# A change to a kernel

A Trainium2 kernel in Tile. Each change is traced through the code before it is run; then its result is given, and at the end why.

## The inputs

From the reference program:

~~~python
D_MODEL = 1024
BATCH = 1
SEQ = 256
DEPTH = 2
DN_HEADS = 4
DN_DK = 128
DN_DV = 128
DN_CONV = 4
DN_CHUNK = 64
DN_WIDTH = DN_HEADS * DN_DV
POOL_WINDOWS = (2, 4, 8, 16)
POOL_GROUP = 128
POOL_WIDTH = POOL_GROUP * len(POOL_WINDOWS)
SA_HEADS = 4
SA_HEAD_DIM = 128
SA_WIDTH = SA_HEADS * SA_HEAD_DIM
IDX_HEADS = 4
IDX_DIM = 64
TOPK_MAX = 256
Q_BLOCK = 128
ROPE_THETA = 10000.0
NORM_EPS = 1e-6
N_BRANCH = 3
BRANCH_WIDTH = 512
SPLIT_SIZES = (DN_WIDTH, DN_WIDTH, DN_WIDTH, DN_WIDTH, DN_HEADS, DN_HEADS,
               POOL_WIDTH, POOL_WIDTH,
               SA_WIDTH, SA_WIDTH, SA_WIDTH, SA_WIDTH, IDX_HEADS * IDX_DIM, IDX_DIM, IDX_HEADS,
               N_BRANCH * D_MODEL)
IN_WIDTH = sum(SPLIT_SIZES)
HEAD_DIM = 64
H_SB = 4
H_FOX = 4
H_MLA = 4
H_DIL = 4
N_HEADS_OUT = H_SB + H_FOX + H_MLA + H_DIL
D_MIX = N_HEADS_OUT * HEAD_DIM
MLA_Q_LORA = 256
MLA_KV_LORA = 128
MLA_NOPE = 64
MLA_ROPE = 32
MLA_V = HEAD_DIM
N_BR = len(DIL_BRANCHES)
N_GROUPS = 4
def setup_inputs(seed=0):
    out = dict(first_inputs(seed))
    for name, value in second_inputs(seed + 1).items():
        if name != "x":
            out[name + "_2"] = value
    return out
def setup_inputs(seed=0):
    import zlib
    import numpy as np
    out = dict(_drawn_inputs(seed))
    spreads = {}
    factors = {'gate_b': 7.077,
     'dn_onorm': 4.514,
     'q_norm': 8.0,
     'k_norm': 8.0,
     'b_forget_2': 8.0,
     'g_cq_2': 8.0,
     'g_ckv_2': 8.0,
     'g_head_2': 5.798,
     'b_group_2': 8.0,
     'b_expert_2': 6.697}
    for name, (base, spread) in spreads.items():
        noise = np.random.default_rng([zlib.crc32(name.encode()), seed]).standard_normal(out[name].shape)
        drawn = base * np.exp(spread * noise) if base else spread * noise
        out[name] = jnp.asarray(drawn.astype(out[name].dtype))
    for name, factor in factors.items():
        out[name] = (out[name] * factor).astype(out[name].dtype)
    return out
~~~

## The kernel

This version passes the check below. Parts that the changes do not touch are left out, as marked.

~~~python
import math
from contextlib import ExitStack, contextmanager
from itertools import chain, cycle
import numpy as np
import concourse.bass as bass
import concourse.tile as tile
from concourse import mybir
F32 = mybir.dt.float32
F32R = mybir.dt.float32r
BF16 = mybir.dt.bfloat16
I32 = mybir.dt.int32
AF = mybir.ActivationFunctionType
OP = mybir.AluOpType
AX = mybir.AxisListType
PSUM = bass.MemoryType.PSUM
T = 256
D = 1024
DEPTH = 2
NEG = -1.0e30
MARK = -3.0e38
SLOTS = 64
NE = 16
ALPHA = (2.0 * DEPTH) ** 0.25
THETA = 10000.0
TOPK = 64
MAGIC = 1597463007.0
AHEAD = 2
ASIDE = ("qc", "kc")
LOG_EXP = "natural_log_exp_and_others"
EXP_TANH = "exp_and_others"
SILU_K = 4
HOLD = 7
HOLD_AT = -1
FULL_A = (1, 5)
LO_G = (1, 3, 5)
WR = 4
WM = 3
WE = 14
WC = 4
RING = 5
OUT_ORDER = (0, 1, 4, 5, 6, 7, 2, 3)
ONE = dict(w4=14, w4s=2, w2=4, w2n=11, w2s=1, w1=14, w1n=13, w1s=3, hi=3, lo=3, j=1)
ONE_P = dict(pd=3, p=2, pn=3)
TWO = dict(w4=18, w4b=5, w2=4, w2a=6, w2b=6, w1=2, w1a=6, w1b=4, wo=4, hi=3, lo=3)
MIX_P = dict(pd=2, p=1, pa=2, pb=3)
MOE_P = dict(p=4, pacc=4)
SLOTS_W = [("w4", 8)] * 18 + [("w4b", 8)] * 5 + [("w2", 4)] * 4 + [("w2b", 4)] * 6 + [("ring", 8)] * RING
SLOTS_1 = [("wo", 8)] * 2 + [("hi", 8), ("lo", 8)] + [("w1", 2)] * 2 + [("w1a", 2)] * 6 + [("w1b", 2)] * 2 + [("w2a", 4)] * 5 + [("x", 8)] * 2
FIRST, SOON = 37, [4, 5, 6, 7]
def _rope(half):
    j = np.arange(half, dtype=np.float32)
    inv = (np.float32(THETA) ** (-(j / np.float32(half)))).astype(np.float32)
    ang = np.arange(T, dtype=np.float32)[:, None] * inv[None, :]
    c, s = np.cos(ang), np.sin(ang)
    lay = lambda a: a.reshape(2, 128, 2 * half).transpose(1, 0, 2).reshape(128, 4 * half)
    return lay(np.concatenate([c, c], 1)), lay(np.concatenate([-s, s], 1))
# ... lines 57 to 113 left out
_FO, _FC, _BO, _BC, _BANDA, _BANDB = _consts()
_PV = {}
_W1 = {}
_W2 = {}
def _lay_t(w):
    k, n = w.shape
    return list(w.reshape(k // 128, 128, n // 128, 128).transpose(2, 1, 0, 3).reshape(n // 128, 128, k))
def _lay_n(w, kk):
    k, n = w.shape
    c = w.reshape(k // 128, 128, n).transpose(1, 0, 2)
    return [c[:, i:i + kk].reshape(128, -1) for i in range(0, k // 128, kk)]
def _pieces(groups, index):
    out = []
    for name, ps in groups:
        index[name] = (len(out), [p.shape[1] for p in ps])
        for p in ps:
            if p.shape[1] < 1024:
                p = np.concatenate([p, np.zeros((128, 1024 - p.shape[1]), p.dtype)], 1)
            out.append(p)
    return np.stack(out)
def _first_pieces(start, n):
    widths = {i0 + j: w for i0, ws in _W1.values() for j, w in enumerate(ws)}
    return [(i, widths[i]) for i in range(start, start + n)]
def arrays(inputs):
    cols = []
    def add(name, a):
        a = np.asarray(a).reshape(-1, 128)
        _PV[name] = (sum(c.shape[0] for c in cols), a.shape[0])
        cols.append(a)
# ... lines 143 to 155 left out
    p1, p2 = [], []
# ... lines 157 to 195 left out
class K:
    def __init__(self, tc, ctx, I, out, stop=None):
        self.tc, self.nc, self.I, self.out, self.stop = tc, tc.nc, I, out, stop
        nc, self.ctx = tc.nc, ctx
        pool = lambda name, bufs, **k: ctx.enter_context(tc.tile_pool(name=name, bufs=bufs, **k))
# ... lines 201 to 205 left out
        const = lambda name, n, dt=F32: self.cp.tile([128, n], dt, name=name)
        self.x = self.xp.tile([128, 2, D], F32, name="x")
        xin = I["x"][0].rearrange("(b p) d -> p b d", p=128)
        nf, nb, nv, nr = _FO["ca"][0], _BO["ident2"][0], _PV["norm_g0"][0], DEPTH * 24
        fc, bc, pv, rv = const("fc", nf), const("bc", nb, BF16), const("pv", nv), const("rv", nr)
        self.first = ctx.enter_context(ExitStack())
        op = self.first.enter_context(tc.tile_pool(name="onec", bufs=1))
        self.sm = self.first.enter_context(tc.tile_pool(name="small1", bufs=2))
        fc1 = op.tile([128, _FC.shape[1] - nf], F32, name="fc1")
        bc1 = op.tile([128, _BC.shape[1] - nb], BF16, name="bc1")
        pv1, rv1 = op.tile([128, I["pv"].shape[1] - nv], F32, name="pv1"), op.tile([128, DEPTH * 264], F32, name="rv1")
# ... lines 217 to 219 left out
        self.last = self.hold = None
        self.warmer = op.tile([128, 512], BF16, name="warmer")
# ... lines 222 to 240 left out
        self.bc = bc
# ... lines 242 to 250 left out
    def phase(self, name, bufs):
        with self.tc.tile_pool(name=name, bufs=1, reuse_waits="tile") as self.wp:
            self.bufs = bufs
            yield
    @contextmanager
    def banks(self, name, bufs):
        with self.tc.tile_pool(name=name, bufs=1, space=PSUM, reuse_waits="tile") as self.pp:
            self.pbufs, self.sub = bufs, ""
            yield
    def _t(self, tag, n, name, shape, dt):
        tag = tag + self.sub if tag + self.sub in self.bufs else tag
        t = self.wp.tile([128, n], dt, name=name, tag=tag, bufs=self.bufs[tag])
        if len(shape) < 2:
            return t
        t = t[:, :math.prod(shape)]
        letters = "abcd"[:len(shape)]
        return t.rearrange("p (%s) -> p %s" % (" ".join(letters), " ".join(letters)),
                           **dict(zip(letters[:-1], shape[:-1])))
    def w4(self, name, *shape, dt=F32):
        return self._t("w4", 1024, name, shape, dt)
    def w2(self, name, *shape, dt=F32):
        return self._t("w2", 512, name, shape, dt)
    def w1(self, name, *shape, dt=F32):
        return self._t("w1", 256, name, shape, dt)
    def big(self, name, n, dt=F32):
        ts = [self.w4(name, 4, T, dt=dt) for _ in range((n + 3) // 4)]
        return [ts[i // 4][:, i % 4] for i in range(n)]
    def s(self, name, *shape, bufs=2, dt=F32):
        return self.sm.tile([128] + list(shape), dt, name=name, bufs=bufs)
    def junk(self, n):
        return self.sm.tile([128, n], BF16, name="junk", tag="junk%d" % n + self.sub, bufs=1)
    def bank(self, tag=None):
        if tag is None:
            tag = "p" + self.sub if "p" + self.sub in self.pbufs else "p"
        return self.pp.tile([128, 512], F32, name=tag, tag=tag, bufs=self.pbufs[tag])
    def dbank(self):
        return self.bank("pd")
    def bank4(self):
        return self.bank().rearrange("p (h n) -> p h n", h=4)
    def mm(self, out, lhsT, rhs, start, stop):
        self.last = self.nc.tensor.matmul(out, lhsT, rhs, start=start, stop=stop, skip_group_check=True)
    def mm3(self, out, lhsT, rhs, start, stop):
        self.mm(out, lhsT[0], rhs[0], start, False)
        self.mm(out, lhsT[0], rhs[1], False, False)
        self.mm(out, lhsT[1], rhs[0], False, stop)
    def warm(self, n, tag=None):
        behind = self.last
        ps = self.bank(tag)[:, :self.warmer.shape[1]]
        for i in range(n):
            self.mm(ps, self.warmer[:, 0:128], self.warmer, True, True)
            if behind is not None:
                self.after(self.last, behind)
    def tr(self, out, in_):
        n = in_.shape[0]
        self.nc.tensor.transpose(out, in_, self.c["ident"][:n, :n])
    def seed(self, out, in_, first):
        self.nc.tensor.matmul(out, in_, self.c["ident"], start=first, stop=False, is_transpose=True,
                              skip_group_check=True)
    def load(self, src, n=1024):
        t = self.ring.tile([128, 1024], F32, name="w", tag="w")
        self.nc.sync.dma_start(t[:, :n], src)
        return t[:, :n]
    def split(self, a, hi, lo, eng=None):
        r = self.nc.scalar.copy(hi, a)
        (eng or self.nc.vector).tensor_tensor(lo, a, hi.bitcast(F32), op=OP.subtract)
        return r
    def piece(self, src, n, name, eng=None):
        w = self.early.pop(0) if self.early else self.load(src, n)
        hi = self.wp.tile([128, 1024], F32R, name="hi", tag="hi", bufs=self.bufs["hi"])[:, :n]
        lo = self.wp.tile([128, 1024], F32R, name="lo", tag="lo", bufs=self.bufs["hi"])[:, :n]
        r = self.split(w, hi, lo, eng or (self.nc.gpsimd if self.ahead > 0 or name in ASIDE else None))
        self.ahead -= 1
        if self.ahead == HOLD_AT and self.hold is not None:
            self.after(r, self.hold)
            self.hold = None
        return hi, lo
    def group(self, blk, l, name):
        if name in self.prepared:
            yield from self.prepared.pop(name)
            return
        i0, ns = (_W1 if blk == 1 else _W2)[name]
        for j, n in enumerate(ns):
            yield self.piece(self.I["p%d" % blk][l, i0 + j, :, :n], n, name)
    def proj_t(self, blk, l, name, act, use, per=1):
        kk = len(act[0])
        i, ps = 0, None
# ... lines 337 to 349 left out
    def proj_n(self, blk, l, name, act, n, use, extra=None):
        kk = len(act[0])
        k, g, ps = 0, 0, None
# ... lines 353 to 370 left out
    def rsqrt(self, dst, a):
        V = self.nc.vector
        sh = list(a.shape)
        t = self.sm.tile(sh, F32, name="rsq_t", tag="rsq_t" + self.sub)
        h = self.sm.tile(sh, F32, name="rsq_h", tag="rsq_h" + self.sub)
        V.tensor_scalar(dst.bitcast(I32), a.bitcast(I32), -0.5, MAGIC, op0=OP.mult, op1=OP.add)
        V.tensor_scalar(h, a, -0.5, None, op0=OP.mult)
        for _ in range(3):
            V.tensor_tensor(t, dst, dst, op=OP.mult)
            V.tensor_tensor(t, t, h, op=OP.mult)
            V.scalar_tensor_tensor(dst, t, 1.5, dst, op0=OP.add, op1=OP.mult)
    def power(self, dst, a, scale, eps):
        A = self.nc.scalar
        A.activation(dst, a, AF.Ln, scale=scale, bias=self.c[eps])
        return A.activation(dst, dst, AF.Exp, scale=-0.5)
    def rstd(self, dst, a, scale, eps):
        self.nc.vector.tensor_scalar(a, a, scale, eps, op0=OP.mult, op1=OP.add)
        self.rsqrt(dst, a)
    def softplus(self, dst, src, shape):
        nc = self.nc
        t = self.s("sp", *shape)
        nc.scalar.activation(t, src, AF.Abs)
        nc.scalar.activation(t, t, AF.Exp, scale=-1.0)
        nc.scalar.activation(t, t, AF.Ln, bias=1.0)
        nc.vector.scalar_tensor_tensor(dst, src, 0.0, t, op0=OP.max, op1=OP.add)
# ... lines 396 to 410 left out
    def after(self, a, b):
        self.tc.add_manual_dep(a.ins, b.ins.name, mybir.DependencyInfo(
            mybir.DependencyClass.NoSync, mybir.DependencyReason.DATA), reason="order")
    def preload(self, table, b):
        r = self.nc.scalar.preload_act_table_set(table)
        self.after(r, b)
        return r
    def transposed(self, src, name, scale=None, bias=None, keep=True, banks=(None,)):
        V, A, G = self.nc.vector, self.nc.scalar, self.nc.gpsimd
# ... lines 420 to 443 left out
    def rope(self, dst, src, cos, sin, half):
        V = self.nc.vector
        n = src.shape[1]
        bc = lambda a: a[:, None, :].to_broadcast([128, n, a.shape[1]])
        t = self.w2("ropet")[:, :n * 2 * half].rearrange("p (n d) -> p n d", n=n)
        V.tensor_tensor(t[:, :, :half], src[:, :, half:], bc(sin[:, :half]), op=OP.mult)
        V.tensor_tensor(t[:, :, half:], src[:, :, :half], bc(sin[:, half:]), op=OP.mult)
        V.tensor_tensor(dst, src, bc(cos), op=OP.mult)
        return t
    def softmax(self, ps, scale, dst):
        V = self.nc.vector
        mx = self.s("mx", 6, bufs=6)
        n = len(ps)
        for i, p in enumerate(ps):
            V.tensor_reduce(mx[:, i:i + 1], p, axis=AX.X, op=OP.max)
        m = mx[:, 0:1]
        if n == 2:
            V.tensor_tensor(m, m, mx[:, 1:2], op=OP.max)
        if isinstance(scale, float):
            V.tensor_scalar(mx[:, 2:3], m, -scale, None, op0=OP.mult)
        else:
            V.tensor_scalar(mx[:, 2:3], m, scale, -1.0, op0=OP.mult, op1=OP.mult)
        o = 0
        for i, p in enumerate(ps):
            w = p.shape[1]
            self.nc.scalar.activation(dst[:, o:o + w], p, AF.Exp, bias=mx[:, 2:3], scale=scale,
                                      accum_out=mx[:, 3 + i:4 + i])
            o += w
        if n == 2:
            V.tensor_tensor(mx[:, 3:4], mx[:, 3:4], mx[:, 4:5], op=OP.add)
        V.reciprocal(mx[:, 5:6], mx[:, 3:4])
        V.tensor_scalar(dst, dst, mx[:, 5:6], None, op0=OP.mult)
    def square(self, tb, hf, vector=False):
        if vector:
            a = self.x[:, tb, hf * 512:(hf + 1) * 512]
            self.nc.vector.scalar_tensor_tensor(self._t("j", 512, "junk", (), BF16), a, 1.0, a, op0=OP.mult, op1=OP.mult,
                                                accum_out=self.squares[:, hf, tb:tb + 1])
            return
        self.nc.scalar.activation(self._t("j", 512, "junk", (), BF16), self.x[:, tb, hf * 512:(hf + 1) * 512], AF.Square,
                                  accum_out=self.squares[:, hf, tb:tb + 1])
    def layer1(self, l):
        nc, I, c, b = self.nc, self.I, self.c, self.b
        V, A = nc.vector, nc.scalar
# ... lines 487 to 489 left out
        bank, bank4, w1, w2, w4, s = self.bank, self.bank4, self.w1, self.w2, self.w4, self.s
        tok = lambda i: slice(i * 128, (i + 1) * 128)
# ... lines 492 to 520 left out
        _, hT = self.transposed(h, "hT", pv["norm_g"], keep=False, banks=("p", "pn", "pd"))
        self.ahead = AHEAD if l else 2
        pt = lambda name, use, **k: self.proj_t(1, l, name, hT, use, **k)
# ... lines 524 to 543 left out
        def conv(g, i, ps):
            y = z[g][:, i]
            tap = lambda j: cw[:, j * 12 + g * 4 + i:j * 12 + g * 4 + i + 1]
            A.activation(y, ps, AF.Copy, scale=tap(3))
            for j in (2, 1, 0):
                d = 3 - j
                V.scalar_tensor_tensor(y[:, d:], ps[:, :T - d], tap(j), y[:, d:], op0=OP.mult, op1=OP.add)
        def silu2(dst, src, t):
            r = A.activation(t, src, AF.Tanh, scale=0.5)
            V.scalar_tensor_tensor(dst, t, 1.0, src, op0=OP.add, op1=OP.mult)
            return r
# ... lines 555 to 573 left out
        ps = bank()
# ... lines 575 to 594 left out
        self.after(A.activation(lk, sk, AF.Ln, bias=c["4e-6"]), table)
# ... lines 596 to 599 left out
        br, nkb, sv = s("br", 2, 4), s("nkb", 4), s("sv", 2, 4)
        V.tensor_tensor(br, beta, rk, op=OP.mult)
# ... lines 602 to 608 left out
        LT, LQ, AT, TT, TN = [], [], [], [], []
        for ch in range(2):
# ... lines 611 to 622 left out
            L = t4("L")
# ... lines 624 to 648 left out
        ps = bank()
# ... lines 650 to 654 left out
        def pairs(ps, lhsT, rhs):
            for h in range(4):
                for o in (up, down):
                    self.mm(ps[o, h], lhsT[o, h], rhs[o, h], True, True)
# ... lines 659 to 696 left out
        v0, S1, wT, v1, qs = t4("v0"), t4("S1"), t4("wT"), t4("v1"), t4("qs")
        ps = bank4()
# ... lines 699 to 701 left out
        ps = bank4()
# ... lines 703 to 705 left out
        ps = bank4()
# ... lines 707 to 709 left out
        ps = bank4()
# ... lines 711 to 714 left out
        ps = bank4()
# ... lines 716 to 719 left out
        on = [t4("on0"), t4("on1")]
# ... lines 721 to 764 left out
        for qb in range(2):
            S = 128 * (qb + 1)
# ... lines 767 to 781 left out
            V.tensor_tensor(sc[:, tok(qb)], sc[:, tok(qb)], b["causal"], op=OP.add)
# ... lines 783 to 799 left out
        for g in range(4):
# ... lines 801 to 803 left out
            A.activation(pls[g], ps[:, :T], AF.Copy, scale=hps[:, g:g + 1])
        zb = w4("zb", 4, T)
        pt("zb", lambda i, ps: silu2(zb[:, i], ps, w1("sz")))
        for g, t in enumerate(pls):
            V.tensor_tensor(t, t, zb[:, g], op=OP.mult)
            self.split(t, ob[0][:, g], ob[1][:, g])
# ... lines 810 to 814 left out
        def gates(n):
            gt[n] = self.big("gt", 8)
            def use(j, ps):
                r = A.activation(gt[n][j], ps, AF.Tanh, scale=0.5, bias=hgb[:, n * 8 + j:n * 8 + j + 1])
                if n == 0 and j == 7:
                    self.preload(LOG_EXP, r)
            pt("g%d" % n, use)
        def branch(n, br, last):
            act = ([br[0][:, j] for j in range(4)], [br[1][:, j] for j in range(4)])
            def use(i, ps):
                if n == 1:
                    V.scalar_tensor_tensor(mg[i], gt[n][i], 1.0, ps, op0=OP.add, op1=OP.mult)
                    return
                t = w1("mt")
                V.scalar_tensor_tensor(t, gt[n][i], 1.0, ps, op0=OP.add, op1=OP.mult)
                V.tensor_tensor(mg[i], mg[i], t, op=OP.add)
                if last:
                    self.split(mg[i], mgs[0][i], mgs[1][i])
            self.proj_t(1, l, "b%d" % n, act, use, per=2)
        gates(1)
        branch(1, ob, False)
        zc = w4("zc", 4, T)
        pt("zc", lambda i, ps: silu2(zc[:, i], ps, w1("sz")))
        gates(2)
        sel = []
        for qb in range(2):
# ... lines 841 to 845 left out
            mk = self.wp.tile([128, T], BF16, name="mk", tag="mk", bufs=2)
# ... lines 847 to 850 left out
        self.sub = "s"
        oc = (w4("och", 4, T, dt=F32R), w4("ocl", 4, T, dt=F32R))
        for h in range(4):
            pT = w2("pT")
            pst = bank()
            for qb in range(2):
                S = 128 * (qb + 1)
                ps = bank("pn")
                self.mm(ps[:, :S], sT["q"][:, h, tok(qb)], sT["k"][:, h, :S], True, False)
                self.mm(ps[:, :S], b["identb"], sel[qb][:, :S], False, True)
                p = w1("p")
                self.softmax([ps[:, :S]], rr["q"][:, qb, h:h + 1], p[:, :S])
                for j in range(qb + 1):
                    o = j * 256 + (qb - j) * 128
                    self.tr(pst[:, o:o + 128], p[:, tok(j)])
            A.copy(pT[:, :384], pst[:, :384])
            ps = bank()
            self.mm(ps[:, 0:256], vn[:, 0, tok(h)], pT[:, 0:256], True, False)
# ... lines 869 to 872 left out
        self.sub = ""
        za = w4("za", 4, T)
        pt("za", lambda i, ps: silu2(za[:, i], ps, w1("sz")))
        oa = (w4("oah", 4, T, dt=F32R), w4("oal", 4, T, dt=F32R))
        for ch in range(2):
            ps = bank4()
            for h in range(4):
                self.tr(ps[:, h], on[ch][:, h])
            t = w2("oat", 4, 128)
            V.scalar_tensor_tensor(t, ps, pv["dn_onorm"], za[:, :, tok(ch)], op0=OP.mult, op1=OP.mult)
            self.split(t, oa[0][:, :, tok(ch)], oa[1][:, :, tok(ch)])
# ... lines 884 to 887 left out
        def use(hf, tb, ps):
            cs = slice(hf * 512, (hf + 1) * 512)
            V.scalar_tensor_tensor(x[:, tb, cs], ps, 0.5, x[:, tb, cs], op0=OP.mult, op1=OP.add)
            if l + 1 < DEPTH:
                self.square(tb, hf)
        self.squares = s("ss", 2, 2)
        self.proj_n(1, l, "out", mgs, 512, use)
    def layer2(self, l, xT, xs):
        nc, I, c, b = self.nc, self.I, self.c, self.b
        V, A = nc.vector, nc.scalar
        pv = {k[:-3]: v for k, v in self.pv.items() if k.endswith("_2" + str(l))}
        rv = self.rv[l]
        bank, bank4, w1, w2, w4, s = self.bank, self.bank4, self.w1, self.w2, self.w4, self.s
        half = lambda h: slice((h % 2) * 64, (h % 2) * 64 + 64)
        tok = lambda i: slice(i * 128, (i + 1) * 128)
        pt = lambda name, use, **k: self.proj_t(2, l, name, xs, use, **k)
        pn = lambda name, n, use: self.proj_n(2, l, name, xs, n, use)
        gh = pv["g_head"]
        act = {}
        def pv_pair(g, parts):
            ps = bank()
            for i, both in enumerate(zip(*parts)):
                for j, (v, p, q0) in enumerate(both):
                    self.mm(ps[j * 64:j * 64 + 64, q0:T], v, p, i == 0, i == len(parts[j]) - 1)
            sq, o = w1("hsq"), w1("ho")
            A.activation(sq, ps[:, :T], AF.Square)
            V.tensor_copy(o, ps[:, :T])
            ps = bank()[:, :T]
            self.mm(ps, c["bdones"], sq, True, True)
            A.activation(sq, ps, AF.Ln, scale=ALPHA ** 2 / 64, bias=c["head"])
            A.activation(sq, sq, AF.Exp, scale=-0.5)
            V.scalar_tensor_tensor(o, o, gh[:, g:g + 1], sq, op0=OP.mult, op1=OP.mult)
            if g % 2 == 0:
                act[g] = self._t("wo", 1024, "og", (2, 2, T), F32R)
                act[g + 1] = act[g][:, 1]
                act[g] = act[g][:, 0]
            hi, lo = act[g][:, 0], act[g][:, 1]
            self.split(o, hi, lo)
            act[g] = (hi, lo)
        def heads(scale, logits, nbr=1):
            pts = []
            for j in range(2):
                pt_ = (w4("pt2")[:, :768], w2("pt1")[:, :384]) if nbr == 3 else (w2("pt")[:, :384],)
                at = lambda br: pt_[br // 2][:, (br % 2) * 384:(br % 2) * 384 + 384]
                for qb in range(2):
                    S = 128 * (qb + 1)
                    p = (w4 if nbr == 3 else w1)("p")[:, :nbr * S]
                    parts, o = [], 0
                    for n in ((2, 1) if nbr == 3 else (1,)):
                        ps = bank()[:, :n * S]
                        for i in range(n):
                            logits(j, qb, ps[:, i * S:i * S + S], o + i)
                        parts.append(ps)
                        o += n
                    self.softmax(parts, scale, p)
                    for br in range(nbr):
                        pst = bank()
                        for i in range(qb + 1):
                            self.tr(pst[:, tok(i)], p[:, br * S + i * 128:br * S + i * 128 + 128])
                        if qb:
                            A.copy(at(br)[:, 128:384], pst[:, 0:256])
                        else:
                            A.copy(at(br)[:, 0:128], pst[:, 0:128])
                pts.append([at(br) for br in range(nbr)])
            return pts
        def weigh(g, pts, values):
            parts = []
            for j in range(2):
                lst = []
                for br, p in enumerate(pts[j]):
                    lst.append((values(j, 0, br), p[:, 0:256], 0))
                    lst.append((values(j, 1, br), p[:, 256:384], 128))
                parts.append(lst)
            pv_pair(g, parts)
        def attend(g, scale, logits, values):
            weigh(g, heads(scale, logits), values)
        wr = self.load(I["wr"][l].rearrange("p k n -> p (k n)"), 160).rearrange("p (k n) -> p k n", k=8)
        gw, bw, sums = s("gw", 8, 20, bufs=1), w1("rbw")[:, :160].rearrange("p (k n) -> p k n", k=8), s("rsum", 2, 20, bufs=1)
        for i, (w, n) in enumerate(((gw, "ln1_g"), (bw, "ln1_b"))):
            V.tensor_tensor(w, wr, pv[n][:, :, None].to_broadcast([128, 8, 20]), op=OP.mult)
            V.tensor_reduce(sums[:, i], w.rearrange("p k n -> p n k"), axis=AX.X, op=OP.add)
        sbqk = w4("sbqk", 4, T)
        pt("sbqk", lambda i, ps: A.activation(sbqk[:, i], ps, AF.Copy, scale=0.125) if i < 2
           else V.tensor_copy(sbqk[:, i], ps))
        self.sub = "a"
        es = []
        for hp in range(2):
            for h in (2 * hp, 2 * hp + 1):
                q, k = sbqk[half(h), hp], sbqk[half(h), 2 + hp]
                ps = bank()
                self.mm(ps[:, 0:256], k[:, tok(0)], q, True, False)
                self.mm(ps[:, 256:384], k[:, tok(1)], q[:, tok(1)], False, False)
                z = ps[:, 0:384]
                a, e = w2("sba")[:, :384], w2("sbe")[:, :384]
                A.activation(a, z, AF.Abs)
                A.activation(a, a, AF.Exp, scale=-1.0)
                A.activation(a, a, AF.Ln, bias=1.0)
                V.scalar_tensor_tensor(a, z, 0.0, a, op0=OP.max, op1=OP.add)
                for o in (0, 256):
                    V.tensor_tensor(a[:, o:o + 128], a[:, o:o + 128], c["striu"], op=OP.mult)
                self.mm(ps[:, 0:256], c["ntril"], a[:, 0:256], False, False)
                self.mm(ps[:, 128:256], c["nones"], a[:, 256:384], False, False)
                self.mm(ps[:, 256:384], c["ntril"], a[:, 256:384], False, False)
                for o in (0, 256):
                    self.mm(ps[:, o:o + 128], b["identb"], b["sb_t"], False, o == 256)
                A.activation(e, z, AF.Exp)
                es.append(e)
        self.sub = ""
        vv = w4("vv", 2, 512)
        pn("vv", 512, lambda g, tb, ps: A.copy(vv[:, tb], ps))
        self.sub = "a"
        for hp in range(2):
            pv_pair(hp, [[(vv[:, 0, h * 64:h * 64 + 64], es[h][:, 0:256], 0),
                          (vv[:, 1, h * 64:h * 64 + 64], es[h][:, 256:384], 128)] for h in (2 * hp, 2 * hp + 1)])
        self.sub = ""
        s2, rr, lf = s("ls2", 2, 2), s("lrr", 2, 2), s("lf", 2, 4)
        kr = s("kr", 2, 32, bufs=1)
        latT = w4("latT", 3, T)
        def use_mla(g, tb, ps):
            lat = w2("lat")
            A.copy(lat[:, :384], ps[:, 0:384])
            V.tensor_tensor(lf[:, tb], ps[:, 416:420], rv["b_forget"], op=OP.add)
            t = self.rope(kr[:, tb:tb + 1], ps[:, None, 384:416], c["cm"][:, tb * 32:tb * 32 + 32],
                          c["sm"][:, tb * 32:tb * 32 + 32], 16)
            V.tensor_tensor(kr[:, tb:tb + 1], kr[:, tb:tb + 1], t, op=OP.add)
            A.activation(w1("junk"), lat[:, 0:256], AF.Square, accum_out=s2[:, 0, tb:tb + 1])
            A.activation(w1("junk")[:, :128], lat[:, 256:384], AF.Square, accum_out=s2[:, 1, tb:tb + 1])
            p2 = bank()
            for i in range(3):
                self.tr(p2[:, tok(i)], lat[:, tok(i)])
            for i in range(3):
                g_ = pv["g_cq"][:, i:i + 1] if i < 2 else pv["g_ckv"]
                A.activation(latT[:, i, tok(tb)], p2[:, tok(i)], AF.Copy, scale=g_)
        pn("mla", 420, use_mla)
        V.tensor_scalar(s2[:, 0], s2[:, 0], 0.5, None, op0=OP.mult)
# ... lines 1023 to 1025 left out
        ps = bank()
        self.mm(ps[:, 0:40], c["ones"], sums.rearrange("p a n -> p (a n)"), True, True)
        V.tensor_copy(cs, ps[:, 0:20])
        V.tensor_tensor(cb, ps[:, 20:40], rv["b_route"], op=OP.add)
        self.sub = "b"
        wuq = self.load(I["w_uq_2"][l].rearrange("(k p) n -> p k n", p=128), 768).rearrange("p (k n) -> p k n", k=2)
        wkv = self.load(I["w_ukv_2"][l], 512)
        mq, mk, mv = w4("mq", 4, T), w4("mk", 4, T), w2("mv", 2, 256)
        for tb in range(2):
            ps = bank()
            for k in range(2):
                self.mm(ps[:, :384], latT[:, k, tok(tb)], wuq[:, k], k == 0, k == 1)
            q = w2("mqn")[:, :384].rearrange("p (h n) -> p h n", h=4)
            A.activation(q, ps[:, :384].rearrange("p (h n) -> p h n", h=4), AF.Copy, scale=rr[:, 0, tb:tb + 1])
            cm, sm = c["cm"][:, tb * 32:tb * 32 + 32], c["sm"][:, tb * 32:tb * 32 + 32]
# ... lines 1041 to 1045 left out
            p4 = ps.rearrange("p (h n) -> p h n", h=4)
            kf = w2("mkn")[:, :384].rearrange("p (h n) -> p h n", h=4)
            A.activation(kf[:, :, 0:64], p4[:, :, 0:64], AF.Copy, scale=rr[:, 1, tb:tb + 1])
            V.tensor_scalar(mv[:, tb].rearrange("p (h n) -> p h n", h=4), p4[:, :, 64:128], rr[:, 1, tb:tb + 1],
                            None, op0=OP.mult)
            V.tensor_copy(kf[:, :, 64:96], kr[:, tb:tb + 1].to_broadcast([128, 4, 32]))
            for src, dst in ((q, mq), (kf, mk)):
                p2 = bank4()
                for h in range(4):
                    self.tr(p2[0:96, h], src[:, h])
                A.copy(dst[0:96, :, tok(tb)], p2[0:96])
        for hp in range(2):
            def logits(j, qb, ps, br):
                h = 2 * hp + j
                self.mm(ps, mq[0:96, h, tok(qb)], mk[0:96, h, :128 * (qb + 1)], True, False)
                self.mm(ps[:, tok(qb)], b["identb"], b["causal"], False, True)
            attend(4 + hp, 96.0 ** -0.5, logits, lambda j, i, br: mv[:, i, (2 * hp + j) * 64:(2 * hp + j) * 64 + 64])
        self.sub = ""
        dT = [w4("dqT", 4, T), w4("dqkT", 4, T), w4("dkT", 4, T)]
        dv = [self.x[:, 0], self.x[:, 1]]
        def use_d(i):
            def f(g, tb, ps):
                if i < 3:
                    d, src = w2("droped", 8, 64), w2("dsrc", 8, 64)
                    A.copy(src, ps.rearrange("p (h n) -> p h n", h=8))
                    t = self.rope(d, src, c["ci"][:, tb * 64:tb * 64 + 64],
                                  c["si"][:, tb * 64:tb * 64 + 64], 32)
                    V.tensor_tensor(d, d, t, op=OP.add)
                    p2 = bank4()
                    for j in range(4):
                        self.tr(p2[:, j], d[:, 2 * j:2 * j + 2].rearrange("p a n -> p (a n)"))
                    A.copy(dT[i][:, :, tok(tb)], p2)
                else:
                    o = (i - 3) * 512
                    A.copy(dv[tb][:, o:o + ps.shape[1]], ps)
            return f
        rot = lambda m: dT[m // 4][:, m % 4]
        for i in range(3):
            pn("d%d" % i, 512, use_d(i))
        pts = []
        self.sub = "b"
        for hp in range(2):
            def logits(j, qb, ps, br):
                m = br * 2 + hp
                self.mm(ps, rot(m)[half(j), tok(qb)], rot(6 + m)[half(j), :128 * (qb + 1)], br in (0, 2), False)
                dm = b["dil%d" % br]
                self.mm(ps, b["identb"], dm[:, 128:384] if qb else dm[:, 0:128], False, br > 0)
            pts.append(heads(0.125, logits, 3))
        self.sub = ""
        fqk = w4("fqk", 4, T)
        pt("fqk", lambda i, ps: A.activation(fqk[:, i], ps, AF.Copy, scale=0.125) if i < 2
           else V.tensor_copy(fqk[:, i], ps))
        self.sub = "a"
        t = s("lst", 2, 4)
        V.tensor_scalar(lf, lf, -1.0, None, op0=OP.mult)
        self.softplus(t, lf, [2, 4])
        V.tensor_scalar(lf, t, -1.0, None, op0=OP.mult)
        for hp in range(2):
            uf = []
            for j in range(2):
                h = 2 * hp + j
                u = w1("uf")
                for ch in range(2):
                    V.tensor_scalar(u[:, tok(ch)], c["triu"], lf[:, ch, h:h + 1], None, op0=OP.mult)
                uf.append(u)
            def logits(j, qb, ps, br):
                h = 2 * hp + j
                self.mm(ps, fqk[half(h), hp, tok(qb)], fqk[half(h), 2 + hp, :128 * (qb + 1)], True, False)
                if qb:
                    self.mm(ps[:, 0:128], lf[:, 0, h:h + 1].to_broadcast([128, 128]), c["stril"], False, False)
                    self.mm(ps[:, 0:128], uf[j][:, tok(1)], c["ones"], False, False)
                self.mm(ps[:, tok(qb)], uf[j][:, tok(qb)], c["stril"], False, False)
                self.mm(ps[:, tok(qb)], b["identb"], b["causal"], False, True)
            attend(2 + hp, 1.0, logits, lambda j, i, br: vv[:, i, 256 + (2 * hp + j) * 64:256 + (2 * hp + j) * 64 + 64])
        self.sub = ""
        for i in (3, 4):
            pn("d%d" % i, 512 if i < 4 else 256, use_d(i))
        self.sub = "b"
        for hp in range(2):
            def values(j, i, br):
                o = br * 256 + (2 * hp + j) * 64
                return dv[i][:, o:o + 64]
            weigh(6 + hp, pts[hp], values)
        self.sub = ""
        po = [[self.bank(t) for _ in range(2)] for t in ("pd", "pb")]
# ... lines 1131 to 1137 left out
        def turn(hf, tb):
            ps = bank("pa").rearrange("p (k n) -> p k n", k=4)
            for k in range(4):
                self.tr(ps[:, k], x[tb][:, tok(hf * 4 + k)])
            (A.copy if tb else V.tensor_copy)(zT[hf][tb], ps)
        for i in range(0, 8, 2):
            for hf in range(2):
# ... lines 1145 to 1147 left out
                for tb in range(2):
# ... lines 1149 to 1151 left out
                    if i == 6:
                        A.copy(x[tb][:, hf * 512:(hf + 1) * 512], po[hf][tb])
                        if hf == 1:
                            turn(0, tb)
# ... lines 1156 to 1158 left out
        for tb in range(2):
            for k in range(8):
                self.mm(pl[:, tb * 120:tb * 120 + 120], zT[k // 4][tb][:, k % 4],
                        gw[:, k, None, :].to_broadcast([128, 6, 20]), k + tb == 0, k == 7)
        self.warm(WR, "pb")
        lg, sh = s("elg", 2, 20, bufs=1), s("esh", 2, 20, bufs=1)
# ... lines 1165 to 1169 left out
        A.activation(x[0], x[0], AF.Identity, scale=r[:, 0:1], bias=nm[:, 0:1])
        nc.gpsimd.tensor_scalar(x[1], x[1], r[:, 1:2], nm[:, 1:2], op0=OP.mult, op1=OP.add)
        return lg
    def stats(self, src):
        V = self.nc.vector
        st, mv, r, nm = self.s("bst", 2, 2, 6), self.s("bmv", 2, 2), self.s("brs", 2), self.s("bnm", 2)
        for i in range(2):
            for tb in range(2):
                V.bn_stats(st[:, tb, i], src[i][tb])
        for tb in range(2):
            V.bn_aggr(mv[:, tb], st[:, tb])
        self.power(r, mv[:, :, 1], 1.0, "norm")
        V.scalar_tensor_tensor(nm, mv[:, :, 0], -1.0, r, op0=OP.mult, op1=OP.mult)
        return mv[:, :, 0], r, nm
    def moe(self, l, zh, lg):
        tc, nc, I, c, b = self.tc, self.nc, self.I, self.c, self.b
        V, A_ = nc.vector, nc.scalar
        pv = {k[:-3]: v for k, v in self.pv.items() if k.endswith("_2" + str(l))}
        bank, w1, w2, w4 = self.bank, self.w1, self.w2, self.w4
        tok = lambda i: slice(i * 128, (i + 1) * 128)
        sm = lambda name, *sh: self.s("e" + name, *sh, bufs=1)
        blocks = []
# ... lines 1192 to 1198 left out
        def stream():
            at_x = iter(range(2))
            for i in order:
                done = 0
                while done < 8:
# ... lines 1204 to 1206 left out
                    elif tag == "ring":
                        t = self.ring.tile([128, 1024], F32, name="w", tag="w")
                    else:
                        t = self.wp.tile([128, n * 128], F32, name="w", tag=tag, bufs=self.bufs[tag])
# ... lines 1211 to 1219 left out
        for _ in range(FIRST + len(SOON)):
            next(todo)
        turns = iter(range(len(blocks)))
        def weights():
            i = next(turns)
            while not have[i]:
                next(todo)
            return [[(o % 4 * 128, t) for o, t in have[i] if o // 4 == k] for k in range(2)]
        part = lambda name, tag, *sh: self._t(tag, 1024, name, sh, F32R)
        zs = [(part("zsh", "hi"), part("zsl", "lo")) for _ in range(2)]
        for tb in range(2):
            last = A_.copy(zs[tb][0], zh[tb])
        self.preload(EXP_TANH, last)
        lo = lambda k, tb, eng: eng.tensor_tensor(zs[tb][1][:, k * 256:k * 256 + 256], zh[tb][:, k * 256:k * 256 + 256],
                                                  zs[tb][0][:, k * 256:k * 256 + 256].bitcast(F32), op=OP.subtract)
# ... lines 1235 to 1239 left out
        for i in range(4):
            for k in range(2):
                for tb in range(2):
                    self.tr(x1b[i][:, k, tok(tb)], zh[tb][:, tok(i * 2 + k)])
        g, e = lg[:, :, 0:4], lg[:, :, 4:20]
        bc = lambda a, n: a[:, :, None].to_broadcast([128, 2, n])
# ... lines 1246 to 1260 left out
        A = self.sm.tile([128, 2, 16], BF16, name="eA", bufs=1)
        V.tensor_scalar(A, mr, MARK, None, op0=OP.is_equal)
# ... lines 1263 to 1270 left out
        def one_hot(e0):
            Ds = [self._t("w1b", 256, "D", (4, SLOTS), F32R) for _ in range(2)]
            for tb in range(2):
                r = V.tensor_tensor(Ds[tb], c["slot"][:, None, :].to_broadcast([128, 4, SLOTS]),
                                pa[:, tb, e0:e0 + 4, None].to_broadcast([128, 4, SLOTS]), op=OP.is_equal)
            Db = self.sm.tile([128, 2, 4, SLOTS], BF16, name="eDb", bufs=2)
            for tb in range(2):
                nc.gpsimd.tensor_copy(Db[:, tb], Ds[tb].bitcast(F32))
            return Ds, Db, r
# ... lines 1280 to 1282 left out
        for _ in range(2):
# ... lines 1284 to 1286 left out
        def gates():
# ... lines 1288 to 1291 left out
            G3 = self.sm.tile([128, 2, 16, 3], BF16, name="eG3", bufs=1)
# ... lines 1293 to 1310 left out
        def x1_half(hf):
            for i in range(2):
                for k in range(2):
                    j = hf * 4 + i * 2 + k
                    self.affine(k, x1t[i][:, k], x1b[hf * 2 + i][:, k], pv["ln1_g"][:, j:j + 1], pv["ln1_b"][:, j:j + 1])
        def seeds(hf):
            for tb in range(2):
                acc[tb][hf] = bank("pacc")
                for k in range(4):
                    self.seed(acc[tb][hf][:, tok(k)], x1t[k // 2][:, k % 2, tok(tb)], k == 0)
        def gather(ks, Ds, xg):
            for k in ks:
                if k % 2 == 0:
                    both = bank()
                ps = both[:, k % 2 * 256:k % 2 * 256 + 256]
                for tb in range(2):
                    self.mm(ps, zs[tb][0][:, tok(k)], Ds[tb], tb + k % 2 == 0, False)
                    self.mm(ps, zs[tb][1][:, tok(k)], Ds[tb], False, tb == 1)
            for k in ks:
                self.affine(k, xg[k], both[:, k % 2 * 256:k % 2 * 256 + 256], pv["ln1_g"][:, k:k + 1], pv["ln1_b"][:, k:k + 1])
        def into_slots(e, after):
            sl = slice(e % 4 * SLOTS, (e % 4 + 1) * SLOTS)
            ps = bank()
            for k in range(8):
                for j, part in enumerate(weights()):
                    for o, w in part:
                        self.mm(ps[j * 64:j * 64 + 64, o:o + w.shape[1]], xg[k][:, sl], w, k == 0, k == 7)
                for f in after.get(k, ()):
                    f()
            a = w2("a")
            A_.copy(a, ps)
            mid.append(a)
        def silu(a):
            ps = bank().rearrange("p (f n) -> p f n", f=4)
            for f in range(4):
                self.tr(ps[:, f], a[:, tok(f)])
            t, h = w1("t", 4, 64), w1("hTe", 4, 64)
            r = A_.activation(t, ps[:, :, 0:64], AF.Tanh, scale=0.5)
            V.scalar_tensor_tensor(t, t, 1.0, ps[:, :, 0:64], op0=OP.add, op1=OP.mult)
            V.tensor_tensor(h, t, ps[:, :, 64:128], op=OP.mult)
            return h, r
# ... lines 1352 to 1359 left out
                self.nc.tensor.transpose(gb[:, tok(tb)], pair(tb), b["identb"])
# ... lines 1361 to 1381 left out
        def add(e, hfs=(0, 1), behind=True):
            _, gT, _, ys = pairs[e]
            behind = self.last if behind else None
            for hf in hfs:
                yh, yl = ys[hf]
                for tb in range(2):
                    for i, y in enumerate((yh, yl)):
                        self.mm(acc[tb][hf], gT[:, tok(tb)], y, False, i == 1 and e + 2 == NE)
                        if behind is not None:
                            self.after(self.last, behind)
# ... lines 1392 to 1445 left out
        def centred(hf, tb):
            return V.scalar_tensor_tensor(zh[tb][:, cut(hf)], acc[tb][hf], mean[:, tb:tb + 1], rows[0][:, cut(hf)],
                                          op0=OP.subtract, op1=OP.mult)
        before = [centred(hf, 0) for hf in range(2)][-1]
# ... lines 1450 to 1458 left out
    def row(self, name, i):
        t = self._t("hi", 1024, "row", (), F32)
        a = self.I[name]
        self.nc.sync.dma_start(t, bass.AP(tensor=a.tensor, offset=a.offset + i * D, ap=[[0, 128], [1, D]]))
        return t
    def overflow(self, l, cnt, G2, zs, pv, sums):
        tc, nc, I = self.tc, self.nc, self.I
        V = nc.vector
        mx = self.sm.tile([128, 1], F32, name="mxc", bufs=1)
        mi = self.sm.tile([128, 1], I32, name="mxi", bufs=1)
# ... lines 1469 to 1474 left out
        g = self.sm.tile([128, 2, 1], F32, name="ovg", bufs=1)
# ... lines 1476 to 1479 left out
        ps = self.bank().rearrange("p (a n) -> p a n", a=2)
# ... lines 1481 to 1510 left out
    def run(self):
# ... lines 1512 to 1521 left out
        self.sm = self.ctx.enter_context(tc.tile_pool(name="small", bufs=2))
        tok = [x[:, 0], x[:, 1]]
# ... lines 1524 to 1540 left out
    def chunks(self, name):
        ts = [self._t("wo", 1024, name, (4, T), F32) for _ in range(2)]
        return [ts[i // 4][:, i % 4] for i in range(8)]
    def chan(self, src, dst, scale, bias):
        for c in range(8):
            ps = self.bank()[:, :T]
            for tb in range(2):
                for i, a in enumerate(src[tb]):
                    self.seed(ps[:, tb * 128:(tb + 1) * 128], a[:, c * 128:(c + 1) * 128], i + tb == 0)
            self.affine(c, dst[c], ps, scale[:, c:c + 1], bias[:, c:c + 1])
        return dst
    def untranspose(self, xT, fin):
        y = [self.w4("y0"), self.w4("y1")]
        for tb in range(2):
            for hf in range(2):
                ps = self.bank()
                for k in range(4):
                    self.tr(ps[:, k * 128:(k + 1) * 128], xT[hf * 4 + k][:, tb * 128:(tb + 1) * 128])
                (self.nc.scalar.copy if hf else self.nc.vector.tensor_copy)(y[tb][:, hf * 512:(hf + 1) * 512], ps)
        fin(y)
def kernel(**inputs):
# ... lines 1562 to 1566 left out
    for name, a in host.items():
        aps[name] = nc.dram_tensor("in_" + name, a.shape, mybir.dt.from_np(a.dtype), kind="ExternalInput").ap()
    out = nc.dram_tensor("out_0", (1, T, D), F32, kind="ExternalOutput").ap()
# ... lines 1570 to 1574 left out
~~~

## The check

Each version is built for the chip and then run in the instruction-level simulator with its race detector on. The run must end, and the outputs must be finite and agree with the reference within bounds. A version can fail by a data race, a semaphore race, a deadlock, NaN or inf, wrong values, a read of memory that it has not written, or a refusal by the build. The simulator fills memory that was never written with NaN and refuses most reads of bytes that still belong to an earlier tile. Tile gives a tile its slot at its first write; tiles of one tag take their slots in the order in which the code first writes them, while other ready work may be reordered; a deadlock over slots is found when the kernel is built.

## Change 1, to the kernel above

~~~diff
--- before.py
+++ after.py
@@ -924,32 +924,30 @@
             hi, lo = act[g][:, 0], act[g][:, 1]
             self.split(o, hi, lo)
             act[g] = (hi, lo)
-        def heads(scale, logits, nbr=1):
-            pts = []
-            for j in range(2):
-                pt_ = (w4("pt2")[:, :768], w2("pt1")[:, :384]) if nbr == 3 else (w2("pt")[:, :384],)
-                at = lambda br: pt_[br // 2][:, (br % 2) * 384:(br % 2) * 384 + 384]
+        def heads(scale, logits, nbr=1, pair=None):
+            pts = [(w4("pt2")[:, :768], w2("pt1")[:, :384]) if nbr == 3 else (w2("pt")[:, :384],) for _ in range(2)]
+            at = lambda j, br: pts[j][br // 2][:, (br % 2) * 384:(br % 2) * 384 + 384]
+            def rest(j, qb, parts):
+                S = 128 * (qb + 1)
+                p = (w4 if nbr == 3 else w1)("p")[:, :nbr * S]
+                self.softmax(parts, scale, p)
+                for br in range(nbr):
+                    pst = bank()
+                    for i in range(qb + 1):
+                        self.tr(pst[:, tok(i)], p[:, br * S + i * 128:br * S + i * 128 + 128])
+                    if qb:
+                        A.copy(at(j, br)[:, 128:384], pst[:, 0:256])
+                    else:
+                        A.copy(at(j, br)[:, 0:128], pst[:, 0:128])
+            if pair:
                 for qb in range(2):
-                    S = 128 * (qb + 1)
-                    p = (w4 if nbr == 3 else w1)("p")[:, :nbr * S]
-                    parts, o = [], 0
-                    for n in ((2, 1) if nbr == 3 else (1,)):
-                        ps = bank()[:, :n * S]
-                        for i in range(n):
-                            logits(j, qb, ps[:, i * S:i * S + S], o + i)
-                        parts.append(ps)
-                        o += n
-                    self.softmax(parts, scale, p)
-                    for br in range(nbr):
-                        pst = bank()
-                        for i in range(qb + 1):
-                            self.tr(pst[:, tok(i)], p[:, br * S + i * 128:br * S + i * 128 + 128])
-                        if qb:
-                            A.copy(at(br)[:, 128:384], pst[:, 0:256])
-                        else:
-                            A.copy(at(br)[:, 0:128], pst[:, 0:128])
-                pts.append([at(br) for br in range(nbr)])
-            return pts
+                    for j, parts in enumerate(pair(qb)):
+                        rest(j, qb, parts)
+            else:
+                for j in range(2):
+                    for qb in range(2):
+                        rest(j, qb, logits(j, qb))
+            return [[at(j, br) for br in range(nbr)] for j in range(2)]
         def weigh(g, pts, values):
             parts = []
             for j in range(2):
@@ -959,8 +957,8 @@
                     lst.append((values(j, 1, br), p[:, 256:384], 128))
                 parts.append(lst)
             pv_pair(g, parts)
-        def attend(g, scale, logits, values):
-            weigh(g, heads(scale, logits), values)
+        def attend(g, scale, values, logits=None, pair=None):
+            weigh(g, heads(scale, logits, pair=pair), values)
         wr = self.load(I["wr"][l].rearrange("p k n -> p (k n)"), 160).rearrange("p (k n) -> p k n", k=8)
         gw, bw, sums = s("gw", 8, 20, bufs=1), w1("rbw")[:, :160].rearrange("p (k n) -> p k n", k=8), s("rsum", 2, 20, bufs=1)
         for i, (w, n) in enumerate(((gw, "ln1_g"), (bw, "ln1_b"))):
@@ -972,11 +970,11 @@
         self.sub = "a"
         es = []
         for hp in range(2):
-            for h in (2 * hp, 2 * hp + 1):
-                q, k = sbqk[half(h), hp], sbqk[half(h), 2 + hp]
-                ps = bank()
-                self.mm(ps[:, 0:256], k[:, tok(0)], q, True, False)
-                self.mm(ps[:, 256:384], k[:, tok(1)], q[:, tok(1)], False, False)
+            both = [bank() for _ in range(2)]
+            for ks, o, qs in ((tok(0), slice(0, 256), slice(0, 256)), (tok(1), slice(256, 384), tok(1))):
+                for ps, h in zip(both, (2 * hp, 2 * hp + 1)):
+                    self.mm(ps[:, o], sbqk[half(h), 2 + hp, ks], sbqk[half(h), hp, qs], o.start == 0, False)
+            for ps in both:
                 z = ps[:, 0:384]
                 a, e = w2("sba")[:, :384], w2("sbe")[:, :384]
                 A.activation(a, z, AF.Abs)
@@ -1055,11 +1053,12 @@
                     self.tr(p2[0:96, h], src[:, h])
                 A.copy(dst[0:96, :, tok(tb)], p2[0:96])
         for hp in range(2):
-            def logits(j, qb, ps, br):
-                h = 2 * hp + j
+            def logits(j, qb):
+                h, ps = 2 * hp + j, bank()[:, :128 * (qb + 1)]
                 self.mm(ps, mq[0:96, h, tok(qb)], mk[0:96, h, :128 * (qb + 1)], True, False)
                 self.mm(ps[:, tok(qb)], b["identb"], b["causal"], False, True)
-            attend(4 + hp, 96.0 ** -0.5, logits, lambda j, i, br: mv[:, i, (2 * hp + j) * 64:(2 * hp + j) * 64 + 64])
+                return [ps]
+            attend(4 + hp, 96.0 ** -0.5, lambda j, i, br: mv[:, i, (2 * hp + j) * 64:(2 * hp + j) * 64 + 64], logits)
         self.sub = ""
         dT = [w4("dqT", 4, T), w4("dqkT", 4, T), w4("dkT", 4, T)]
         dv = [self.x[:, 0], self.x[:, 1]]
@@ -1085,12 +1084,29 @@
         pts = []
         self.sub = "b"
         for hp in range(2):
-            def logits(j, qb, ps, br):
-                m = br * 2 + hp
-                self.mm(ps, rot(m)[half(j), tok(qb)], rot(6 + m)[half(j), :128 * (qb + 1)], br in (0, 2), False)
-                dm = b["dil%d" % br]
-                self.mm(ps, b["identb"], dm[:, 128:384] if qb else dm[:, 0:128], False, br > 0)
-            pts.append(heads(0.125, logits, 3))
+            def pair(qb):
+                S = 128 * (qb + 1)
+                one = lambda j, br, ps, start: self.mm(ps, rot(br * 2 + hp)[half(j), tok(qb)],
+                                                       rot(6 + br * 2 + hp)[half(j), :S], start, False)
+                mask = lambda ps, m: self.mm(ps, b["identb"], m, False, True)
+                m3 = self.bc[:, _BO["dil0"][0]:_BO["dil0"][0] + 1152].rearrange("p (b n) -> p b n", b=3)
+                p0, p1 = bank(), bank()
+                if qb == 0:
+                    for br in range(3):
+                        for j, ps in enumerate((p0, p1)):
+                            one(j, br, ps[:, br * S:br * S + S], br == 0)
+                    for ps in (p0, p1):
+                        mask(ps[:, :384], m3[:, :, 0:128])
+                    return [p0[:, :384]], [p1[:, :384]]
+                last = (bank(), bank("p"))
+                for br in range(3):
+                    for j in range(2):
+                        one(j, br, last[j][:, :S] if br == 2 else (p0, p1)[j][:, br * S:br * S + S], br != 1)
+                for j, ps in enumerate((p0, p1)):
+                    mask(ps, m3[:, 0:2, 128:384])
+                    mask(last[j][:, :S], m3[:, 2, 128:384])
+                return [p0, last[0][:, :S]], [p1, last[1][:, :S]]
+            pts.append(heads(0.125, None, 3, pair))
         self.sub = ""
         fqk = w4("fqk", 4, T)
         pt("fqk", lambda i, ps: A.activation(fqk[:, i], ps, AF.Copy, scale=0.125) if i < 2
@@ -1108,15 +1124,19 @@
                 for ch in range(2):
                     V.tensor_scalar(u[:, tok(ch)], c["triu"], lf[:, ch, h:h + 1], None, op0=OP.mult)
                 uf.append(u)
-            def logits(j, qb, ps, br):
-                h = 2 * hp + j
-                self.mm(ps, fqk[half(h), hp, tok(qb)], fqk[half(h), 2 + hp, :128 * (qb + 1)], True, False)
-                if qb:
-                    self.mm(ps[:, 0:128], lf[:, 0, h:h + 1].to_broadcast([128, 128]), c["stril"], False, False)
-                    self.mm(ps[:, 0:128], uf[j][:, tok(1)], c["ones"], False, False)
-                self.mm(ps[:, tok(qb)], uf[j][:, tok(qb)], c["stril"], False, False)
-                self.mm(ps[:, tok(qb)], b["identb"], b["causal"], False, True)
-            attend(2 + hp, 1.0, logits, lambda j, i, br: vv[:, i, 256 + (2 * hp + j) * 64:256 + (2 * hp + j) * 64 + 64])
+            def pair(qb):
+                both = [bank()[:, :128 * (qb + 1)] for _ in range(2)]
+                for j, ps in enumerate(both):
+                    self.mm(ps, fqk[half(j), hp, tok(qb)], fqk[half(j), 2 + hp, :128 * (qb + 1)], True, False)
+                for j, ps in enumerate(both):
+                    h = 2 * hp + j
+                    if qb:
+                        self.mm(ps[:, 0:128], lf[:, 0, h:h + 1].to_broadcast([128, 128]), c["stril"], False, False)
+                        self.mm(ps[:, 0:128], uf[j][:, tok(1)], c["ones"], False, False)
+                    self.mm(ps[:, tok(qb)], uf[j][:, tok(qb)], c["stril"], False, False)
+                    self.mm(ps[:, tok(qb)], b["identb"], b["causal"], False, True)
+                return [[ps] for ps in both]
+            attend(2 + hp, 1.0, lambda j, i, br: vv[:, i, 256 + (2 * hp + j) * 64:256 + (2 * hp + j) * 64 + 64], pair=pair)
         self.sub = ""
         for i in (3, 4):
             pn("d%d" % i, 512 if i < 4 else 256, use_d(i))
~~~

### Trace

1. The hunks, in order.
- `heads`: both `pts` tiles are declared up front; softmax and transposes move into `rest`; the `pair` path runs qb outer, j inner. Tags w4b, w2b, w2a, w1a, w1b, pa, pb.
- `attend`: new argument order `(g, scale, values, logits, pair)`.
- Stick-breaking block: two `pa` banks are open together and the two heads' matmuls interleave.
- MLA `logits`: takes its own `pb` bank and returns `[ps]`.
- Dilated `pair`: `p0`, `p1`, `last[0]` in pb, `last[1]` in `p`; new view `m3`; masks merged over branches.
- Forgetting `pair`: two `pa` banks, `half(j)` for `half(h)`.

2. Slot counts. Layer 2 names pd, p, pa and pb, which match `MIX_P = dict(pd=2, p=1, pa=2, pb=3)`, 8 banks in all. SBUF counts come from `TWO`. `run`, which opens the pools, is left out. No tag or buffer count changes, so there is no growth in space.

3. Call signatures. MLA passes `values` third and `logits` fourth; forgetting passes `values` third and `pair=pair`. `heads(0.125, None, 3, pair)` never calls `logits`. `at(j, br)` takes `j` as an argument, and each closure over `hp` is consumed within its own trip.

4. Stick-breaking operands and written-bits. First trip: `ps[:, 0:256]`, lhsT `sbqk[half(h), 2+hp, tok(0)]`, rhs `sbqk[half(h), hp, 0:256]`, start True as `o.start == 0`. Second trip: `ps[:, 256:384]`, keys `tok(1)`, queries `tok(1)`, start False. These are the old k and q operands. The Trainium skill, "PSUM — Partial Sum Buffer", states that a first matmul clears the bits of only the bank that holds its output. Head 1's start therefore leaves head 0's bank alone, and columns 256:384 are overwritten with their bits clear. That page also warns that two row tiles writing one bank collide. Here rows 0:64 go to `both[0]` and rows 64:128 to `both[1]`, two live tiles in two banks.

5. Stick-breaking slots. Can two open banks starve pa=2? hp=0 takes both. Each is released after `A.activation(e, z, AF.Exp)`, which needs only w2a: at h=3, three kept `e`, one `a` and the new `e` make 5 of 6. hp=1 then takes the banks as they come free.

6. MLA. The same two matmuls land in `bank()[:, :128*(qb+1)]`. The loop stays j outer; logits bank plus `pst` is 2 of 3 pb. The tile() calls for `pt` moved earlier, but slots are given at first write, which is still the `A.copy` in `rest`.

7. Dilated values, qb=0, S=128. br=0 starts `p0[:, 0:128]` and `p1[:, 0:128]`. br=1 and br=2 write 128:256 and 256:384 without start, on cleared bits, so they overwrite. `mask(ps[:, :384], m3[:, :, 0:128])` adds 3×128 = 384 columns, all written. The softmax gets one part of 384 columns, n=1, sum in `mx[:, 3:4]`, into `p[:, :384]`. `rest` reads `br*128`, the same branch order.

8. Dilated values, qb=1, S=256. `br != 1` gives a start for br=0 on `p0/p1[:, 0:256]`, none for br=1 on 256:512, and a start for br=2 on `last[j][:, :256]`, a separate bank. `mask(ps, m3[:, 0:2, 128:384])` covers 2×256 = 512 columns, exactly one bank, which is the limit for one matmul. `m3[:, 2, 128:384]` covers 256. The parts are 512 + 256 = 768 = `nbr*S`. Operand indices `br*2+hp` and `6+br*2+hp` equal the old `m` and `6+m`; the largest is 11, `dT[2][:, 3]`.

9. Row tiles in the dilated block. j=0 writes only `p0` and `last[0]` from rows 0:64; j=1 writes only `p1` and `last[1]` from rows 64:128. The mask contracts over all 128 rows of `identb`, so it is not a second row tile of the 64-row mode, which is the case the collision rule names. The Trainium skill, "TensorE: Matmul & The Clock Gate", states that matmuls start and end in program order, so the mask adds after the logits.

10. The view `m3`. It is bf16 SBUF, like `identb`, with partitions in dim 0 and later steps of 384 and 1 elements inside the row: a legal moving operand with 384 or 512 elements matching the output columns. Who writes it? `self.bc = bc`, of width `_BO["ident2"][0]`. The old slice `dm[:, 128:384]` and 1152 = 3×384 agree with three masks of 384 columns in a row. Whether dil0, dil1, dil2 lie adjacent in `bc` is set in `_consts` and `__init__`, left out.

11. Dilated PSUM slots, qb=1. Is pb exhausted? `p0`, `p1`, `last[0]` hold all 3. `rest(0, 1)` first runs the softmax, whose two Exp activations are the last readers of `p0` and `last[0]`; they need `mx` (6 buffers) and a w4b slot, not a pb slot. Two banks come free. `pst` for br=0 and br=1 take them from the free pool, and br=2 follows the copy of br=0. `p1` need not be released for any of this. `last[1]` uses tag `p`, one buffer; its last printed users before this block are the `bank4()` tiles in `use_d(0..2)`, copied out to `dT`, which the logits need anyway. hp=1's `last[1]` waits for hp=0's softmax of j=1, which is earlier in the code and does not depend on it.

12. w4b, 5 slots, at the last trip hp=1. Two `pt2` tiles from hp=0 stay until `weigh`; `mq` and `mk` are finished. First writes in code order: p(q0,j0) makes 3, pt2(j0) 4, p(q0,j1) 5, pt2(j1) waits for p(q0,j0), whose transposes come earlier. Then four `pt2` plus one `p`. p(q1,j0) waits for p(q0,j1); its `pst` tiles precede `p0` of qb=1 in pb order, so they have their banks. p(q1,j1) waits for the three transposed branches of p(q1,j0), which step 11 shows complete with `p1` still held. The count touches 5 and never needs 6. w2b holds four `pt1` of 6.

13. Coverage of `pts`. qb=0 writes 0:128 and qb=1 writes 128:384 of each `at(j, br)`, for both j. `weigh` reads 0:256 and 256:384, all written.

14. Forgetting block. `half(j)` equals `half(h)` since h%2 = j. Each bank gets a start over its S columns, and the later accumulations fall inside them. With pa=2 both are held; softmax of j=0 frees `both[0]` using a w1a slot (two `uf` plus `p`, of 6), `pst` takes it, then j=1 does likewise. The qb=1 pair follows both `pst` copies. Two `pt` tiles sit in w2a.

15. Synchronisation. The diff holds no manual semaphores and removes no `after` edge. All new accesses go through tiles whose dependencies Tile tracks.

16. Weighing. No fault follows from the printed lines. The tightest place is qb=1, hp=1 of the dilated block, with pb at 3 of 3 and w4b at 5 of 5; `last = (bank(), bank("p"))` closes it, leaving two pb banks free after the first softmax. The riskiest new read is `m3`, whose width 1152 fits the old slices but whose layout is unseen. The forecast is a pass.

Verdict before the run: it passes the check (chance of passing: 82 in 100).

### Result

The version passed the check. It also gave the right result on a Trainium2 chip.

## Why change 1 passed

A near version failed with a data race:

~~~text
PsumBankConflict: PSUM bank conflict (core 0): PE WRITE(pb_8866) and the earlier PE WRITE(pb_8866) both use PSUM bank 6, partitions 0-31, and nothing orders them: the earlier instruction is PE instruction #5176 and engine PE is only synchronized with PE instructions through #5172. PSUM collision: two Tensor Engine matmuls from different row tiles (stationary operands at SBUF partitions 64 and 0, tiling mode 64x128) write the same PSUM bank quadrant (partitions 0-127 and 0-127) without ordering. The PE array runs different row tiles of one tiling mode concurrently; on trn2 this is NRT error 1004 (PSUM_COLLISION) at 4 or more fp32 columns per matmul and silently wrong sums at 1-2 columns.
[cut]
~~~

From that version to this one:

~~~diff
--- before.py
+++ after.py
@@ -1099,14 +1099,12 @@
                         mask(ps[:, :384], m3[:, :, 0:128])
                     return [p0[:, :384]], [p1[:, :384]]
-                p2 = bank()
-                at = lambda j, br: (p2, j * S) if br == 2 else ((p0, p1)[j], br * S)
-                for a, o in zip((0, 1, 2), (2, 0, 1)):
-                    for j, br in ((0, a), (1, o)):
-                        ps, at_ = at(j, br)
-                        one(j, br, ps[:, at_:at_ + S], br == 0 or (j, br) == (1, 2))
-                for ps in (p0, p1):
+                last = (bank(), bank("p"))
+                for br in range(3):
+                    for j in range(2):
+                        one(j, br, last[j][:, :S] if br == 2 else (p0, p1)[j][:, br * S:br * S + S], br != 1)
+                for j, ps in enumerate((p0, p1)):
                     mask(ps, m3[:, 0:2, 128:384])
-                mask(p2, m3[:, 2, None, 128:384].to_broadcast([128, 2, 256]))
-                return [p0, p2[:, :S]], [p1, p2[:, S:]]
+                    mask(last[j][:, :S], m3[:, 2, 128:384])
+                return [p0, last[0][:, :S]], [p1, last[1][:, :S]]
             pts.append(heads(0.125, None, 3, pair))
         self.sub = ""
~~~

The change interleaves two heads whose 64-row operands come from `half(j)`: SBUF partitions 0:64 for j=0 and 64:128 for j=1. These are two row tiles of the PE array. The Trainium skill, "PSUM — Partial Sum Buffer", states that different row tiles may not write one bank at once and that software must keep them apart. The message gives the same rule.

The tightest place is the dilated `pair` at qb=1. Branches 0 and 1 fill `p0` and `p1` (2×256 = 512 columns each), so branch 2 needs more room. The near version put both heads' branch 2 into one bank, `(p2, j * S)`, at columns 0:256 and 256:512. The message names two PE writes to one pb tile, stationary operands at partitions 64 and 0. In the lines that differ only `p2` is written by both heads, so those are `one(1, 2, ...)` and `one(0, 2, ...)`, the second and fifth matmuls of the loop. Disjoint columns in one bank do not help.

`last = (bank(), bank("p"))` gives each head its own bank, so `last[0]` takes only rows 0:64 and `last[1]` only rows 64:128. The fourth bank comes from tag `p`, since `p0`, `p1` and `last[0]` fill `pb=3`. The `both` pairs in the stick-breaking and forgetting blocks likewise hold one head per bank.

The trace in hindsight. Step 9 decided it: each row tile writes only its own banks at qb=1; step 4 did the same for the stick-breaking block. Step 16 credited `last = (bank(), bank("p"))` for the slot count; the near version shows that the line also prevents the row-tile conflict. Step 10 rested on `_consts` and `__init__`, left out; the correct values settle that `m3` covers dil0, dil1, dil2 in order. Step 2 took the pool counts from `MIX_P` and `TWO` with `run` left out; the completed build settles the slot counts of steps 11 and 12.

To carry over. When matmuls of two heads with 64-row operands from different partition halves are interleaved, list for each PSUM bank which row tile writes it. Where two row tiles of one tiling mode would write the same PSUM bank quadrant with nothing ordering them, give each its own PSUM tile, even where the columns are disjoint, and the extra bank must fit the buffer count of its tag.
